# A change to a kernel

A Trainium2 kernel in raw Bass. Each change is traced through the code before it is run; then its result is given, and at the end why.

## The inputs

From the reference program:

~~~python
D_MODEL = 2048
BATCH = 1
SEQ = 256
DEPTH = 2
MIX = D_MODEL
D_MLA = MIX // 2
D_CONV = MIX - D_MLA
N_HEADS = 8
NOPE_DIM = 128
ROPE_DIM = 64
V_DIM = D_MLA // N_HEADS
QK_DIM = NOPE_DIM + ROPE_DIM
Q_LORA = 512
KV_LORA = 256
ROPE_THETA = 10000.0
Q_BLOCK = 128
CONV_K = 31
IN_COLS = Q_LORA + KV_LORA + ROPE_DIM + D_MLA + 2 * D_CONV + D_CONV
EPS = 1e-6
DEPTH_2 = 1
GRID_W = 64
D_MIX = D_MODEL
NH_A = 4
DH_A = D_MIX // 2 // NH_A
W_A = NH_A * DH_A
NH_B = 8
DH_B = (D_MIX - W_A) // NH_B
W_B = NH_B * DH_B
CHUNK = 64
WIN_ROWS_MAX = 8
WIN_COLS = 16
D_FF = ((8 * D_MODEL // 3 + 255) // 256) * 256
CONV_W = 3
N_MOD = 6
N_GATES = 4 * NH_A
IN_SIZES = (W_A, W_A, W_A, W_A, N_GATES, W_B, W_B, W_B)
IN_COLS_2 = sum(IN_SIZES)
IN_SPLITS = tuple(int(s) for s in np.cumsum(IN_SIZES)[:-1])
_drawn_inputs = setup_inputs
def setup_inputs(seed=0):
    out = dict(first_inputs(seed))
    for name, value in second_inputs(seed + 1).items():
        if name != "x":
            out[name + "_2"] = value
    return out
def setup_inputs(seed=0):
    import zlib
    import numpy as np
    out = dict(_drawn_inputs(seed))
    spreads = {}
    factors = {'ada_b': 2.794,
     'q_lat_g': 8.0,
     'kv_lat_g': 3.987,
     'q_norm_g': 8.0,
     'k_norm_g': 8.0,
     'glu_b': 8.0,
     'dw_b': 5.653,
     'conv_ln_g': 3.042,
     'conv_ln_b': 8.0,
     'b_pw': 5.612,
     'g_norm1_2': 8.0,
     'g_head_a_2': 45.2,
     'rpb_2': 8.0,
     'g_norm2_2': 8.0,
     'conv_b_2': 23.698,
     'g_final_2': 8.595}
    for name, (base, spread) in spreads.items():
        noise = np.random.default_rng([zlib.crc32(name.encode()), seed]).standard_normal(out[name].shape)
        drawn = base * np.exp(spread * noise) if base else spread * noise
        out[name] = __import__('jax').numpy.asarray(drawn.astype(out[name].dtype))
    for name, factor in factors.items():
        out[name] = (out[name] * factor).astype(out[name].dtype)
    return out
~~~

## The kernel

This version passes the check below. Parts that the changes do not touch are left out, as marked.

~~~python
from contextlib import ExitStack
import math
import concourse.bass as bass
from concourse import mybir
F32 = mybir.dt.float32
F32R = mybir.dt.float32r
I32 = mybir.dt.int32
ALU = mybir.AluOpType
ACT = mybir.ActivationFunctionType
AX_X = mybir.AxisListType.X
P = 128
T = 256
TT = T // P
DM = 2048
KT = DM // P
LAYERS = 2
NH = 8
NOPE, ROPE, QLORA, KVLORA = 128, 64, 512, 256
QK = NOPE + ROPE
HALF = ROPE // 2
DC = 1024
CT = DC // P
TAPS = 31
NHA, DHA = 4, 256
DFF = 5632
FT = DFF // P
GRID = 64
ROWS = T // GRID
WIN_ROWS, WIN_COLS = 8, 16
EPS = 1e-6
FAR = -1e30
CB = 256
UK = 8
UNIT = UK * CB
RAW, PARTS = 4, 2
GROUP = 2048
PAD = 2 * GRID - 1
ROPE_THETA = 10000.0
ROUND = 1.5 * 2.0 ** 23
PI_IN = 3.1415925
TWO_PI = (6.28125, 1.93500518798828125e-3, 3.01991598195675e-7)
class Product:
    def __init__(self, name, weights, blocks, cols, units, body, kind, hi, lo, col, ada=None):
        self.name, self.weights, self.blocks, self.cols = name, weights, blocks, cols
        self.units, self.body, self.kind, self.hi, self.lo = units, body, kind, hi, lo
        self.col, self.ada = col, ada
        self.u0 = self.b0 = 0
    def unit(self, i, k, u):
        per = self.body * len(self.units)
        fixed = self.u0 + k * len(self.units) + u
        return i * per + fixed, fixed
def program(nc, a, out):
    ctx = ExitStack()
    base = -(-nc.sbuf_base // 32) * 32
    with ctx:
        def at(name, kb, shape, dt=F32):
            return nc.alloc_sbuf_tensor_at(name, shape, dt, offset=base + int(kb * 1024))
        def sem(name):
            return ctx.enter_context(nc.semaphore(name))
        def bank(name):
            return ctx.enter_context(nc.psum_tensor(name, [P, 512], F32))
# ... lines 62 to 65 left out
        h_hi = at("h_hi", 80, [P, KT, T], F32R)
        h_lo = at("h_lo", 96, [P, KT, T], F32R)
        un_hi = at("un_hi", 80, [P, CT, T], F32R)
        un_lo = at("un_lo", 88, [P, CT, T], F32R)
# ... lines 70 to 86 left out
        pos_i = at("pos_i", 118 + 704 / 1024, [P, TT], I32)
        pos_f = at("pos_f", 118 + 736 / 1024, [P, TT])
        W0 = 118.75
        ada_raw = at("ada_raw", W0, [P, 2, GROUP])
        ada_acc = at("ada_acc", W0 + 16, [P, GROUP])
        causal = at("causal", W0 + 24, [P, TT, T])
        g_qk = at("g_qk", W0 + 26, [P, LAYERS, 2, QK])
# ... lines 94 to 102 left out
        UW = TAPS - 1 + T
# ... lines 104 to 155 left out
        G_hi = at("G_hi", W0, [P, FT, T], F32R)
        G_lo = at("G_lo", W0 + 44, [P, FT, T], F32R)
# ... lines 158 to 164 left out
        rpb_pad = nc.dram_tensor("rpb_pad", [NH * (2 * WIN_ROWS - 1), PAD], F32).ap()
        w_loaded = [sem(f"w_loaded{s}") for s in range(RAW)]
        g_free = [sem("g_free0"), sem("g_free1")]
        ada_loaded = [sem("ada_loaded0"), sem("ada_loaded1")]
        w_hi_done = sem("w_hi_done")
        w_split = sem("w_split")
        w_used = sem("w_used")
        ada_used = sem("ada_used")
        const_loaded = sem("const_loaded")
        x_loaded = sem("x_loaded")
        c_loaded = sem("c_loaded")
        ident_zero = sem("ident_zero")
# ... lines 177 to 179 left out
        silu_done = sem("silu_done")
# ... lines 181 to 235 left out
        gate_bias_loaded = sem("gate_bias_loaded")
        sel_done = sem("sel_done")
        glu_tap = sem("glu_tap")
        full = [(0, UK), (UK, UK)]
        prods = []
        def product(*args, **kw):
            g = Product(*args, **kw)
            if prods:
                g.u0 = prods[-1].u0 + prods[-1].blocks * len(prods[-1].units)
                g.b0 = prods[-1].b0 + prods[-1].blocks
            prods.append(g)
            return g
        def plain(start):
            return lambda i, k, B: start + (i * B + k) * CB
        O_ROPE, O_GATE = QLORA + KVLORA, QLORA + KVLORA + ROPE
        O_U, O_CG = O_GATE + DC, O_GATE + 3 * DC
        G = {}
        for l in range(LAYERS):
            wi = a["w_in"][l]
            G["lat", l] = product("lat", wi, 3, CB, full, 3, "a", h_hi, h_lo, plain(0))
            G["krope", l] = product("krope", wi, 1, ROPE, full, 1, "b", h_hi, h_lo, plain(O_ROPE))
            G["u", l] = product("u", wi, 8, CB, full, 2, "a", h_hi, h_lo,
                                lambda i, k, B: O_U + i * CB + (1 - k) * DC, ada=(2 + 3 * l, 0, 2))
            G["gate", l] = product("gate", wi, 4, CB, full, 2, "a", h_hi, h_lo, plain(O_GATE),
                                   ada=(3 + 3 * l, 0, 2))
            G["cgate", l] = product("cgate", wi, 4, CB, full, 2, "a", h_hi, h_lo, plain(O_CG),
                                    ada=(3 + 3 * l, 8, 2))
            G["pw", l] = product("pw", a["w_pw"][l], 4, CB, [(0, 8)], 4, "a", un_hi, un_lo, plain(0))
            G["q", l] = product("q", a["w_q_up"][l], 4, 2 * QK, [(0, 4)], 4, "b",
                                lat_hi[:, 0:4, :], lat_lo[:, 0:4, :],
                                lambda i, k, B: (i * B + k) * 2 * QK)
            G["kv", l] = product("kv", a["w_kv_up"][l], 8, CB, [(0, 2)], 4, "b",
                                 lat_hi[:, 4:6, :], lat_lo[:, 4:6, :], plain(0))
            G["out", l] = product("out", a["w_out"][l], 8, CB, full, 2, "a", h_hi, h_lo, plain(0),
                                  ada=(4 + 3 * l, 0, 2))
        w2 = a["w_in_2"][0]
        O_KA, O_VA, O_OA, O_G = DC, 2 * DC, 3 * DC, 4 * DC
        O_QB = O_G + 4 * NHA
        G["qb"] = product("qb", w2, 4, CB, full, 2, "a", h_hi, h_lo, plain(O_QB), ada=(8, 0, 2))
        G["kb"] = product("kb", w2, 4, CB, full, 2, "a", h_hi, h_lo, plain(O_QB + DC), ada=(8, 8, 2))
        G["vb"] = product("vb", w2, 4, CB, full, 2, "b", h_hi, h_lo, plain(O_QB + 2 * DC))
        G["qa"] = product("qa", w2, 4, CB, full, 2, "a", h_hi, h_lo, plain(0), ada=(9, 0, 2))
        G["ka"] = product("ka", w2, 4, CB, full, 2, "a", h_hi, h_lo, plain(O_KA), ada=(9, 8, 2))
        G["va"] = product("va", w2, 4, CB, full, 2, "b", h_hi, h_lo, plain(O_VA), ada=(10, 0, 2))
        G["oa"] = product("oa", w2, 4, CB, full, 2, "a", h_hi, h_lo, plain(O_OA), ada=(10, 8, 2))
        G["mg"] = product("mg", w2, 1, 4 * NHA, full, 1, "b", h_hi, h_lo, plain(O_G))
        G["out2"] = product("out2", a["w_out_2"][0], 8, CB, full, 2, "a", h_hi, h_lo, plain(0),
                            ada=(11, 0, 2))
        G["up"] = product("up", a["w_up_2"][0], 2 * FT // 2, CB, full, 2, "a", h_hi, h_lo,
                          lambda i, k, B: i * CB + (1 - k) * DFF)
        G["down"] = product("down", a["w_down_2"][0], 8, CB,
                            [(k, min(UK, FT - k)) for k in range(0, FT, UK)], 2, "a", G_hi, G_lo,
                            plain(0))
        after = {id(g): n for g, n in zip(prods, prods[1:] + [None])}
        PA, PB, PC = 236, 348, 476
# ... lines 291 to 303 left out
        USE = {n: i for i, n in enumerate(uses)}
        def stat_write(pe, use):
            if USE[use]:
                pe.wait_ge(stat_read, USE[use])
        def stat_wait(e, use):
            e.wait_ge(stat_ready, USE[use] + 1)
        X_TR, PAR_TR, QK_TR, Y_TR = 0, 8, [11, 27], 43
# ... lines 311 to 315 left out
        par_sources.append([a["g_head_a_2"][0], a["g_norm2_2"][0], a["g_final_2"], a["conv_b_2"][0], a["conv_w_2"][0, 0]])
        par_sources.append([a["conv_w_2"][0, 1], a["conv_w_2"][0, 2]])
        n_const = sum(len(v) for v in par_sources) + 3 * LAYERS + 2
        def bodies(e, g, step):
            n = g.blocks // g.body
            if n > 1:
                with e.Fori(0, n) as i:
                    for k in range(g.body):
                        step(i, k)
            else:
                for k in range(g.body):
                    step(0, k)
        def ahead(e, g, prep, finish):
            n = g.blocks // g.body
            follower = after[id(g)]
            def one(i, k, last):
                if k + 1 < g.body:
                    prep(g, i, k + 1)
                elif not last:
                    prep(g, i + 1, 0)
                elif follower is not None and len(follower.units) <= PARTS:
                    prep(follower, 0, 0)
                finish(i, k)
                if last and follower is not None and len(follower.units) > PARTS:
                    prep(follower, 0, 0)
            if n > 1:
                with e.Fori(0, n - 1) as i:
                    for k in range(g.body):
                        one(i, k, False)
            for k in range(g.body):
                one(n - 1, k, k == g.body - 1)
        def wait_loaded(e, g, i, k, u):
            per, fixed = g.body * len(g.units), g.unit(0, k, u)[1]
            e.wait_ge(w_loaded[fixed % RAW], i * (16 * per // RAW) + 16 * (fixed // RAW + 1))
        def wait_full(e, g, i, k):
            e.wait_ge(w_used, g.unit(i, k, len(g.units) - 1)[0] + 1)
        def wait_out(e, g):
            for p in range(2):
                e.wait_ge(g_free[p], 2 * ((g.b0 + g.blocks + 1 - p) // 2))
        def half(g, k, q):
            cols = T if g.kind == "a" else g.cols
            return banks_g[(g.b0 + k) % 2][q][:, 0:cols]
        def freed(ins, g, k):
            ins.then_inc(g_free[(g.b0 + k) % 2], 1)
        def wait_read(e, g, i, k, q):
            e.wait_ge(g_free[(g.b0 + k) % 2], i * g.body + (2 * ((g.b0 + k) // 2) + q + 1))
        def tile_of(t, i, k, q, B, first=0):
            return t[:, bass.ds(i * (2 * B) + (2 * k + q + first), 1), :].rearrange("p a b -> p (a b)")
        def col_of(t, i, k, q, B, first):
            return t[:, bass.ds(i * (2 * B) + (2 * k + q + first), 1)]
        def ada_parts(g, i, k):
            if g.ada is not None:
                n, m0, per = g.ada
                for s in range(per):
                    fixed = m0 + per * k + s
                    yield n, i * (per * g.body) + fixed, i * (per * g.body // 2), fixed
        block = ctx.enter_context(nc.Block())
        @block.sync
        def _(sp):
            def ada_load(n, m, slot):
                w, grp, _ = groups[n]
                src = w.rearrange("(p m) n -> p m n", m=KT)[:, bass.ds(m, 1), grp * GROUP:(grp + 1) * GROUP]
                sp.dma_start(ada_raw[:, slot:slot + 1, :], src).then_inc(ada_loaded[slot], 16)
            def load(g, i, k):
                for u, (k0, nk) in enumerate(g.units):
                    n, fixed = g.unit(i, k, u)
                    if fixed >= RAW:
                        sp.wait_ge(w_split, n - RAW + 1)
                    src = g.weights.rearrange("(k p) n -> p k n", p=P)[
                        :, k0:k0 + nk, bass.ds(g.col(i, k, g.body), g.cols)]
                    dst = w_raw[:, fixed % RAW, 0:nk * g.cols].rearrange("p (k n) -> p k n", k=nk)
                    sp.dma_start(dst, src).then_inc(w_loaded[fixed % RAW], 16)
                for n, m, _, fixed in ada_parts(g, i, k):
                    sp.wait_ge(ada_used, m + 17 * n)
                    ada_load(n, m, fixed % 2)
            for n in range(2):
                for m in range(KT):
                    if n or m >= 2:
                        sp.wait_ge(ada_used, 17 * n + m)
                    ada_load(n, m, m % 2)
            for g in prods:
                if g is G["up"]:
                    load(g, 0, 0)
                    n = g.blocks // g.body
                    with sp.Fori(0, n - 1) as i:
                        load(g, i, 1)
                        load(g, i + 1, 0)
                    load(g, n - 1, 1)
                else:
                    bodies(sp, g, lambda i, k: load(g, i, k))
            for b in range(8):
                sp.wait_ge(tr_read, Y_TR + b + 1)
                t, c = b // 4, b % 4
                sp.dma_start(out[0, t * P:(t + 1) * P, c * 512:(c + 1) * 512],
                             y_tok[:, t, c * 512:(c + 1) * 512]).then_inc(stored, 16)
            sp.wait_ge(stored, 16 * 8)
        @block.gpsimd
        def _(pool):
            steps = [0]
            def link(ins):
                steps[0] += 1
                ins.then_inc(pool_step, 1)
                pool.wait_ge(pool_step, steps[0])
            pool.memset(ident[:], 0.0).then_inc(ident_zero, 1)
            pool.wait_ge(ident_zero, 1)
            pool.affine_select(out=ident[:], in_=ident[:], compare_op=ALU.not_equal, fill=1.0, base=0,
                               pattern=[[-1, P]], channel_multiplier=1).then_inc(ident_done, 1)
            pool.memset(eps_t[:], EPS)
            pool.memset(ones[:], 1.0).then_inc(ones_done, 1)
            link(pool.memset(causal[:], 0.0))
            for t in range(TT):
                ins = pool.affine_select(out=causal[:, t, :], in_=causal[:, t, :], compare_op=ALU.is_ge,
                                         fill=FAR, base=P * t, pattern=[[-1, T]], channel_multiplier=1)
            ins.then_inc(mask_done, 1)
            wait_out(pool, G["out", LAYERS - 1])
            link(pool.memset(lower[:], 0.0))
            for t in range(TT):
                ins = pool.affine_select(out=lower[:, t, :], in_=lower[:, t, :], compare_op=ALU.is_ge,
                                         fill=FAR, base=-P * t, pattern=[[1, T]], channel_multiplier=-1)
            ins.then_inc(mask_done, 1)
            nrow = NH * (2 * WIN_ROWS - 1)
            link(pool.memset(zrow[:], 0.0))
            pool.dma_start(rpb_pad, zrow[0:nrow, 0:PAD]).then_inc(pad_stored, 16)
            pool.wait_ge(pad_stored, 16)
            mid = GRID - WIN_COLS
            pool.dma_start(rpb_pad[:, mid:mid + 2 * WIN_COLS - 1],
                           a["rpb_2"][0].rearrange("h r c -> (h r) c")).then_inc(pad_stored, 16)
            pool.wait_ge(pad_stored, 32)
            for r in range(ROWS):
                g0 = GRID * (r % 2)
                for h in range(NH):
                    src = bass.AP(rpb_pad.tensor, (h * (2 * WIN_ROWS - 1) + WIN_ROWS - 1 - r) * PAD,
                                  [[1, GRID], [PAD, ROWS], [1, GRID]])
                    pool.dma_start(bias[g0:g0 + GRID, r // 2, h], src).then_inc(bias_loaded, 16)
            pool.wait_ge(bias_loaded, 16 * ROWS * NH)
            every = bias[:].rearrange("p t h r c -> p (t h r) c")
            nv, near, outer = 2 * NH * ROWS, WIN_COLS // 2, GRID - WIN_COLS
            for g0 in range(0, P, GRID):
                left = every[g0:g0 + GRID, :, 0:outer]
                link(pool.affine_select(out=left, in_=left, compare_op=ALU.is_ge, fill=FAR,
                                        base=near - (GRID - 1), pattern=[[0, nv], [1, outer]],
                                        channel_multiplier=1))
                right = every[g0:g0 + GRID, :, WIN_COLS:GRID]
                ins = pool.affine_select(out=right, in_=right, compare_op=ALU.is_ge, fill=FAR,
                                        base=(GRID - 1) + near - 1 - WIN_COLS,
                                        pattern=[[0, nv], [-1, outer]], channel_multiplier=-1)
                ins.then_inc(bias_masked, 1)
            wait_out(pool, G["mg"])
            link(pool.memset(sel[:], 0.0))
            link(pool.affine_select(out=sel[:], in_=sel[:], compare_op=ALU.not_equal, fill=1.0, base=0,
                                    pattern=[[-1, NHA], [0, P]], channel_multiplier=1))
            pool.dma_start(g_bias[:], a["b_gates_2"][0].rearrange("(k r) -> r k", r=NHA),
                           allow_slow_non_contiguous=True).then_inc(gate_bias_loaded, 16)
            pool.memset(one_row[:], 1.0).then_inc(sel_done, 1)
        @block.scalar
        def _(act):
            steps = [0]
            def link(ins):
                steps[0] += 1
                ins.then_inc(act_step, 1)
                act.wait_ge(act_step, steps[0])
# ... lines 477 to 494 left out
            def tr_copy(n, dst):
                act.wait_ge(tr_ready, n + 1)
                sz = 1
                for d in dst.shape[1:]:
                    sz *= d
                src = ring3[n % 3][0:dst.shape[0], 0:sz]
                if len(dst.shape) == 3:
                    src = src.rearrange("p (a b) -> p a b", b=dst.shape[2])
                act.activation(dst, src, ACT.Copy).then_inc(tr_read, 1)
            for b in range(8):
                tr_copy(X_TR + b, xT[:, 2 * b:2 * b + 2, :])
# ... lines 506 to 508 left out
            act.wait_ge(rope_reduced, 1)
            act.activation(sinT[:], wrap[:, 0], ACT.Sin)
            act.activation(cosT[:], wrap[:, 1], ACT.Sin).then_inc(rope_done, 1)
            def prep(g, i, k):
                for u, (k0, nk) in enumerate(g.units):
                    n, fixed = g.unit(i, k, u)
                    if fixed >= PARTS:
                        act.wait_ge(w_used, n - PARTS + 1)
                    wait_loaded(act, g, i, k, u)
                    sz = nk * g.cols
                    act.activation(w_hi[:, fixed % PARTS, 0:sz], w_raw[:, fixed % RAW, 0:sz],
                                   ACT.Copy).then_inc(w_hi_done, 1)
            def none(i, k):
                pass
            def halves(g, dst, func, bias_of=None, view=lambda x: x):
                def finish(i, k):
                    wait_full(act, g, i, k)
                    for q in range(2):
                        kw = {} if bias_of is None else {"bias": bias_of(i, k, q)}
                        freed(act.activation(dst(i, k, q), view(half(g, k, q)), func, **kw), g, k)
                ahead(act, g, prep, finish)
            def norm(r, buf, shift):
                if r == 0:
                    act.wait_ge(tr_read, X_TR + 8)
                else:
                    wait_out(act, [G["out", 0], G["out", 1], G["out2"], G["down"]][r - 1])
                for j in range(4):
                    act.activation(buf[:, 4 * j:4 * j + 4, :], xT[:, 4 * j:4 * j + 4, :],
                                   ACT.Square).then_inc(sq_ready, 1)
                stat_wait(act, f"norm{r}")
                act.activation(rstd[:, 0, :], stat[:, 0:T], ACT.Sqrt, scale=1.0 / DM,
                               bias=eps_t[:]).then_inc(stat_read, 1)
                if shift is not None:
                    for t in range(KT):
                        act.wait_ge(t_ready, KT * r + t + 1)
                        act.activation(h_hi[:, t, :], buf[:, t, :], ACT.Identity,
                                       bias=mod[:, shift, t:t + 1]).then_inc(h_hi_ready, 1)
            def attention(at_, lg, pt):
                def exps(n):
                    act.wait_ge(max_ready, n + 1)
                    s = n % 2
                    for t in range(TT):
                        ins = act.activation(lg[:, s, t, :], lg[:, s, t, :], ACT.Exp, bias=negmax[:, s, t:t + 1],
                                             accum_out=sums[:, s, t:t + 1])
                    ins.then_inc(exp_ready, 1)
                exps(NH * at_)
                for h in range(NH):
# ... lines 556 to 559 left out
                    act.activation(pt[:, n % 2], bankT[:].rearrange("p (t q) -> p t q", t=TT),
                                   ACT.Copy).then_inc(pt_out, 1)
            def split_mix(n, src):
                for j in range(4):
                    act.activation(h_hi[:, 4 * j:4 * j + 4, :], src[:, 4 * j:4 * j + 4, :],
                                   ACT.Copy).then_inc(mix_hi_done, 1)
            prep(prods[0], 0, 0)
            for l in range(LAYERS):
# ... lines 568 to 573 left out
                def gate_of_u(i, k, g=g, l=l, p0=p0):
                    if k == 1:
                        return
                    wait_full(act, g, i, k)
                    wait_read(act, g, i - 1, 1, 1)
                    for q in range(2):
                        ins = act.activation(sig[:, q, :], half(g, k, q), ACT.Sigmoid,
                                             bias=par[:, bass.ds(i * 2 + p0 + 78 + q, 1)])
                        freed(ins, g, k)
# ... lines 583 to 602 left out
                link(ins)
                act.activation(un_hi[:], conv[:], ACT.Copy).then_inc(un_hi_done, 1)
                ahead(act, G["pw", l], prep, none)
                halves(G["q", l], lambda i, k, q: q_tok[:, q, 2 * k:2 * k + 2, :], ACT.Copy,
                       view=lambda x: x.rearrange("p (h d) -> p h d", h=2))
                g = G["kv", l]
                def kv_out(i, k, g=g):
                    wait_full(act, g, i, k)
                    for q in range(2):
                        src = half(g, k, q)
                        act.activation(k_tok[:, q, bass.ds(i * g.body + k, 1), 0:NOPE].rearrange("p a b -> p (a b)"),
                                       src[:, 0:NOPE], ACT.Copy)
                        freed(act.activation(v_tok[:, q, bass.ds(i * (g.body * P) + k * P, P)],
                                             src[:, NOPE:2 * NOPE], ACT.Copy), g, k)
# ... lines 617 to 625 left out
                act.wait_ge(o_read, NH * (l + 1))
                wait_out(act, G["pw", l])
                split_mix(l, mixsrc)
                ahead(act, G["out", l], prep, none)
            norm(2, scr2, 6)
            flip = lambda x: x.rearrange("p (r c) -> p r c", c=GRID)
            halves(G["qb"], lambda i, k, q: flip(tile_of(qbT, i, k, q, 2))[:, :, ::-1], ACT.Copy, view=flip)
            halves(G["kb"], lambda i, k, q: tile_of(kbT, i, k, q, 2), ACT.Copy)
# ... lines 634 to 636 left out
            halves(G["qa"], lambda i, k, q: tile_of(qaT, i, k, q, 2), ACT.Copy)
            halves(G["ka"], lambda i, k, q: tile_of(kaT, i, k, q, 2), ACT.Copy)
            halves(G["va"], lambda i, k, q: va_tok[:, q, bass.ds(i * (2 * CB) + k * CB, CB)], ACT.Copy)
            halves(G["oa"], lambda i, k, q: tile_of(oaT, i, k, q, 2), ACT.Sigmoid)
# ... lines 641 to 673 left out
            def glu_act(i, k, g=g):
                for q in range(2):
                    if k == 0:
                        wait_read(act, g, i, 0, q)
                        act.activation(glu[:, q, :], glu[:, q, :], ACT.Gelu,
                                       bias=par[:, bass.ds(i * 2 + PB + 40 + q, 1)]).then_inc(glu_out, 1)
                    else:
                        wait_read(act, g, i, 1, q)
                        act.activation(tile_of(G_hi, i, 0, q, 1), glu[:, q, :], ACT.Copy).then_inc(G_hi_done, 1)
            ahead(act, g, prep, glu_act)
            ahead(act, G["down"], prep, none)
# ... lines 685 to 688 left out
        def _(dve):
            steps = [0]
            def link(ins):
                steps[0] += 1
                ins.then_inc(dve_step, 1)
                dve.wait_ge(dve_step, steps[0])
            def ada_zero(n):
                ada_zeroed = dve.memset(ada_acc[:], 0.0)
                ada_zeroed.then_inc(ada_used, 1)
            def ada_add(n, m, slot, load_count):
                dve.wait_ge(ada_loaded[slot], load_count)
                dve.wait_ge(ada_used, m + 17 * n + 1)
                dve.scalar_tensor_tensor(out=ada_acc[:], in0=ada_raw[:, slot, :],
                                         scalar=c_act[:, 0 if n < 6 else 1, bass.ds(m, 1)],
                                         in1=ada_acc[:], op0=ALU.mult, op1=ALU.add).then_inc(ada_used, 1)
            def mod_out(n):
                stat_wait(dve, f"mod{n}")
                b = groups[n][2]
                ins = dve.tensor_tensor(mod[:, n, :], stat[:, 0:KT], par[:, b:b + KT], ALU.add)
                ins.then_inc(stat_read, 1)
                dve.wait_ge(stat_read, USE[f"mod{n}"] + 1)
            def ada_start(n):
                ada_zero(n)
                for m in range(KT):
                    ada_add(n, m, m % 2, 16 * ((KT * n + m) // 2 + 1))
            def prep(g, i, k):
                for u, (k0, nk) in enumerate(g.units):
                    n, fixed = g.unit(i, k, u)
                    dve.wait_ge(w_hi_done, n + 1)
                    sz = nk * g.cols
                    dve.tensor_tensor(w_lo[:, fixed % PARTS, 0:sz], w_raw[:, fixed % RAW, 0:sz],
                                      w_hi[:, fixed % PARTS, 0:sz].bitcast(F32), ALU.subtract).then_inc(w_split, 1)
            def through(g, finish=None):
                def both(i, k):
                    for n, m, half_i, fixed in ada_parts(g, i, k):
                        ada_add(n, m, fixed % 2, half_i * 16 + 16 * ((KT * n + fixed) // 2 + 1))
                    if finish is not None:
                        finish(i, k)
                if g.ada is not None and g.ada[1] == 0:
                    ada_zero(g.ada[0])
                ahead(dve, g, prep, both)
            def norm(r, buf, gain, scale, shift):
                if scale is not None:
                    link(dve.scalar_tensor_tensor(out=gainA[:], in0=mod[:, scale, :], scalar=1.0,
                                                  in1=par[:, gain:gain + KT], op0=ALU.add, op1=ALU.mult))
                    per_tile = gainA[:]
                else:
                    per_tile = par[:, gain:gain + KT]
                dve.wait_ge(stat_read, USE[f"norm{r}"] + 1)
                link(dve.reciprocal(rstd[:, 0, :], rstd[:, 0, :]))
                for t in range(KT):
                    ins = dve.scalar_tensor_tensor(out=buf[:, t, :], in0=xT[:, t, :], scalar=per_tile[:, t:t + 1],
                                                   in1=rstd[:, 0, :], op0=ALU.mult, op1=ALU.mult)
                    ins.then_inc(t_ready, 1)
                if shift is not None:
                    for t in range(KT):
                        dve.wait_ge(h_hi_ready, KT * r + t + 1)
                        dve.scalar_tensor_tensor(out=h_lo[:, t, :], in0=buf[:, t, :], scalar=mod[:, shift, t:t + 1],
                                                 in1=h_hi[:, t, :].bitcast(F32), op0=ALU.add,
                                                 op1=ALU.subtract).then_inc(h_ready, 1)
            def attention(at_, lg, scale, mask_of, finish):
                def soft(h):
                    n = NH * at_ + h
                    dve.wait_ge(scores_ready, n + 1)
                    s = n % 2
                    link(dve.scalar_tensor_tensor(out=lg[:, s], in0=bankS[:].rearrange("p (t k) -> p t k", t=TT),
                                                  scalar=scale, in1=mask_of(h), op0=ALU.mult, op1=ALU.add))
                    link(dve.reduce_max(negmax[:, s, :], lg[:, s], AX_X))
                    dve.tensor_scalar(negmax[:, s, :], negmax[:, s, :], -1.0, None, ALU.mult).then_inc(max_ready, 1)
                def normalise(h):
                    n = NH * at_ + h
                    dve.wait_ge(exp_ready, n + 1)
                    s = n % 2
                    link(dve.reciprocal(rsums[:, s, :], sums[:, s, :]))
                    for t in range(TT):
                        ins = dve.tensor_scalar(lg[:, s, t, :], lg[:, s, t, :], rsums[:, s, t:t + 1], None, ALU.mult)
                    ins.then_inc(p_ready, 1)
                def output(h):
                    dve.wait_ge(o_ready, NH * at_ + h + 1)
                    finish(h).then_inc(o_read, 1)
                soft(0)
                for h in range(NH):
# ... lines 771 to 775 left out
                output(NH - 1)
            def split_mix(n, src):
                for j in range(4):
                    dve.wait_ge(mix_hi_done, 4 * n + j + 1)
                    dve.tensor_tensor(h_lo[:, 4 * j:4 * j + 4, :], src[:, 4 * j:4 * j + 4, :],
                                      h_hi[:, 4 * j:4 * j + 4, :].bitcast(F32), ALU.subtract).then_inc(mix_ready, 1)
            def residual(g, n):
                def finish(i, k):
                    wait_full(dve, g, i, k)
                    for q in range(2):
                        x = tile_of(xT, i, k, q, 2)
                        ins = dve.scalar_tensor_tensor(out=x, in0=half(g, k, q), scalar=col_of(mod[:, n, :], i, k, q, 2, 0),
                                                       in1=x, op0=ALU.mult, op1=ALU.add)
                        freed(ins, g, k)
                return finish
# ... lines 791 to 805 left out
            link(dve.tensor_tensor(turns, turns, cosT[:], ALU.add))
            dve.tensor_scalar(turns, turns, PI_IN, -PI_IN, ALU.min, ALU.max).then_inc(rope_reduced, 1)
            dve.wait_ge(tr_read, PAR_TR + 3)
            mod_out(0)
# ... lines 810 to 819 left out
                def value_of_u(i, k, g=g, l=l, p0=p0):
                    if k == 0:
                        return
                    wait_full(dve, g, i, k)
                    wait_read(dve, g, i, 0, 1)
                    for q in range(2):
                        dst = u_pad[:, bass.ds(i * 2 + q, 1), TAPS - 1:UW].rearrange("p a b -> p (a b)")
                        ins = dve.scalar_tensor_tensor(out=dst, in0=half(g, k, q),
                                                       scalar=par[:, bass.ds(i * 2 + p0 + 70 + q, 1)],
                                                       in1=sig[:, q, :], op0=ALU.add, op1=ALU.mult)
                        freed(ins, g, k)
# ... lines 831 to 872 left out
                def pw_out(i, k, g=g, p0=p0):
                    wait_full(dve, g, i, k)
                    for q in range(2):
                        c = 2 * k + q
                        freed(dve.scalar_tensor_tensor(out=cgate[:, c, :], in0=half(g, k, q),
                                                       scalar=par[:, p0 + 110 + c:p0 + 111 + c], in1=cgate[:, c, :],
                                                       op0=ALU.add, op1=ALU.mult), g, k)
# ... lines 880 to 944 left out
            for h in range(NHA):
# ... lines 946 to 955 left out
                for d in range(2):
# ... lines 957 to 967 left out
                    dve.wait_ge(num_read, n + 1)
                dve.tensor_tensor(hA[:, 2 * h:2 * h + 2, :], hA[:, 2 * h:2 * h + 2, :], htmp[:], ALU.add).then_inc(hA_done, 1)
                dve.wait_ge(hA_done, h + 1)
            dve.wait_ge(stat_read, USE[f"hA{NHA - 1}"] + 1)
# ... lines 972 to 982 left out
            def glu_dve(i, k, g=g):
                wait_full(dve, g, i, k)
                for q in range(2):
                    if k == 0:
                        src, acc = half(g, k, q), glu[:, q, :]
                        w = [par[:, bass.ds(i * 2 + first + q, 1)] for first in (PB + 84, PC, PC + FT)]
                        dve.tensor_scalar(acc, src, w[1], None, ALU.mult).then_inc(glu_tap, 1)
                        dve.wait_ge(glu_tap, i * 4 + 2 * q + 1)
                        dve.scalar_tensor_tensor(out=acc[:, 1:T], in0=src[:, 0:T - 1], scalar=w[0], in1=acc[:, 1:T],
                                                 op0=ALU.mult, op1=ALU.add).then_inc(glu_tap, 1)
                        dve.wait_ge(glu_tap, i * 4 + 2 * q + 2)
                        ins = dve.scalar_tensor_tensor(out=acc[:, 0:T - 1], in0=src[:, 1:T], scalar=w[2],
# ... lines 995 to 1000 left out
                if k == 1:
                    for q in range(2):
                        dve.wait_ge(G_hi_done, i * 2 + q + 1)
                        dve.tensor_tensor(tile_of(G_lo, i, 0, q, 1), glu[:, q, :],
                                          tile_of(G_hi, i, 0, q, 1).bitcast(F32), ALU.subtract).then_inc(G_ready, 1)
                    dve.wait_ge(G_ready, i * 2 + 2)
            through(g, glu_dve)
# ... lines 1008 to 1010 left out
        def _(pe):
            def multiply(g, ready=None):
                def step(i, k):
                    b = g.b0 + k
                    if b >= 2:
                        pe.wait_ge(g_free[b % 2], i * g.body + 2 * (b // 2))
                    for u, (k0, nk) in enumerate(g.units):
                        n, fixed = g.unit(i, k, u)
# ... lines 1019 to 1035 left out
            def summed(use, tiles, cols=T):
                stat_write(pe, use)
                for n, x in enumerate(tiles):
                    last = pe.matmul(stat[:, 0:cols], ones[:], x, start=(n == 0), stop=(n == len(tiles) - 1))
                last.then_inc(stat_ready, 1)
            def reduce_mod(n):
                pe.wait_ge(ada_used, 17 * (n + 1))
                stat_write(pe, f"mod{n}")
                for t in range(KT):
                    last = pe.matmul(stat[:, t:t + 1], ada_acc[:, t * P:(t + 1) * P], ones[:, 0:1], start=True, stop=True)
                last.then_inc(stat_ready, 1)
            def norm(r, buf):
                stat_write(pe, f"norm{r}")
                for t in range(KT):
                    if t % 4 == 0:
                        pe.wait_ge(sq_ready, 4 * r + t // 4 + 1)
                    last = pe.matmul(stat[:, 0:T], ones[:], buf[:, t, :], start=(t == 0), stop=(t == KT - 1))
                last.then_inc(stat_ready, 1)
            def tr_bank(n):
                if n >= 3:
                    pe.wait_ge(tr_read, n - 2)
                return ring3[n % 3]
            def attention(at_, scores, v_of, lg, pt):
                def score(h):
                    if h:
                        pe.wait_ge(max_ready, NH * at_ + h)
                    scores(h).then_inc(scores_ready, 1)
# ... lines 1063 to 1141 left out
                def scores(h):
                    for t in range(TT):
                        o = bankS[:, t * T:(t + 1) * T]
                        pe.matmul(o, qnT[:, h, t * P:(t + 1) * P], knT[:, h, :], start=True, stop=False)
                        last = pe.matmul(o, qrT[:, h, t * P:(t + 1) * P], krT[:, h, :],
                                         start=False, stop=True)
                    return last
# ... lines 1149 to 1159 left out
            def scores2(h):
                for t in range(TT):
                    last = pe.matmul(bankS[:, t * T:(t + 1) * T], qbT[:, h, t * P:(t + 1) * P], kbT[:, h, :],
                                     start=True, stop=True)
                return last
# ... lines 1165 to 1235 left out
_INS = ["x", "c", "positions", "ada_w", "ada_b", "norm_g", "w_in", "q_lat_g", "w_q_up", "kv_lat_g", "w_kv_up",
# ... lines 1237 to 1239 left out
def kernel(**inputs):
# ... lines 1241 to 1246 left out
    a = {n[3:]: nc.dram_tensor(n, v.shape, mybir.dt.from_np(v.dtype), kind="ExternalInput").ap()
         for n, v in arrays.items()}
    out = nc.dram_tensor("out_0", (1, T, DM), F32, kind="ExternalOutput").ap()
# ... lines 1250 to 1253 left out
~~~

## The check

Each version is built for the chip and then run in the instruction-level simulator with its race detector on. The run must end, and the outputs must be finite and agree with the reference within bounds. A version can fail by a data race, a semaphore race, a deadlock, NaN or inf, wrong values, a read of memory that it has not written, or a refusal by the build. The simulator fills memory that was never written with NaN and refuses most reads of bytes that still belong to an earlier tile. The race detector takes semaphore waits and drains, with what follows from them, as order. Queue order serves between TensorE's matmuls and transposes, except in the row-tile case below; on another engine it does not order a compute instruction's write after an earlier compute instruction's read, whatever the distance. It also counts as data races, when nothing orders them, two engines on one PSUM bank and 32-partition quadrant, reads included; two matmuls from different row tiles of one tiling mode into one bank and quadrant; and two Pool instructions in which different Q7 cores both read or both write the same 16 partitions, the cores being counted from each operand's start partition. A wait on an engine's compute instruction covers its earlier compute instructions. Most reads of SBUF or PSUM bytes last written under another tensor's name are refused, padding included.

## Change 1, to the kernel above

~~~diff
--- before.py
+++ after.py
@@ -30,10 +30,13 @@
 EPS = 1e-6
 FAR = -1e30
 CB = 256
-UK = 8
+UK = 4
 UNIT = UK * CB
-RAW, PARTS = 4, 2
+RAW, PARTS = 8, 4
 GROUP = 2048
+AC = 1024
+AU = KT * GROUP // AC
+ASLOTS = 4
 PAD = 2 * GRID - 1
 ROPE_THETA = 10000.0
 ROUND = 1.5 * 2.0 ** 23
@@ -87,7 +90,7 @@
         pos_i = at("pos_i", 118 + 704 / 1024, [P, TT], I32)
         pos_f = at("pos_f", 118 + 736 / 1024, [P, TT])
         W0 = 118.75
-        ada_raw = at("ada_raw", W0, [P, 2, GROUP])
+        ada_raw = at("ada_raw", W0, [P, ASLOTS, AC])
         ada_acc = at("ada_acc", W0 + 16, [P, GROUP])
         causal = at("causal", W0 + 24, [P, TT, T])
         g_qk = at("g_qk", W0 + 26, [P, LAYERS, 2, QK])
@@ -165,7 +168,7 @@
         rpb_pad = nc.dram_tensor("rpb_pad", [NH * (2 * WIN_ROWS - 1), PAD], F32).ap()
         w_loaded = [sem(f"w_loaded{s}") for s in range(RAW)]
         g_free = [sem("g_free0"), sem("g_free1")]
-        ada_loaded = [sem("ada_loaded0"), sem("ada_loaded1")]
+        ada_loaded = [sem(f"ada_loaded{s}") for s in range(ASLOTS)]
         w_hi_done = sem("w_hi_done")
         w_split = sem("w_split")
         w_used = sem("w_used")
@@ -236,7 +239,7 @@
         gate_bias_loaded = sem("gate_bias_loaded")
         sel_done = sem("sel_done")
         glu_tap = sem("glu_tap")
-        full = [(0, UK), (UK, UK)]
+        full = [(k, UK) for k in range(0, KT, UK)]
         prods = []
         def product(*args, **kw):
             g = Product(*args, **kw)
@@ -255,36 +258,36 @@
             G["lat", l] = product("lat", wi, 3, CB, full, 3, "a", h_hi, h_lo, plain(0))
             G["krope", l] = product("krope", wi, 1, ROPE, full, 1, "b", h_hi, h_lo, plain(O_ROPE))
             G["u", l] = product("u", wi, 8, CB, full, 2, "a", h_hi, h_lo,
-                                lambda i, k, B: O_U + i * CB + (1 - k) * DC, ada=(2 + 3 * l, 0, 2))
+                                lambda i, k, B: O_U + i * CB + (1 - k) * DC, ada=(2 + 3 * l, 0))
             G["gate", l] = product("gate", wi, 4, CB, full, 2, "a", h_hi, h_lo, plain(O_GATE),
-                                   ada=(3 + 3 * l, 0, 2))
+                                   ada=(3 + 3 * l, 0))
             G["cgate", l] = product("cgate", wi, 4, CB, full, 2, "a", h_hi, h_lo, plain(O_CG),
-                                    ada=(3 + 3 * l, 8, 2))
-            G["pw", l] = product("pw", a["w_pw"][l], 4, CB, [(0, 8)], 4, "a", un_hi, un_lo, plain(0))
-            G["q", l] = product("q", a["w_q_up"][l], 4, 2 * QK, [(0, 4)], 4, "b",
+                                    ada=(3 + 3 * l, 16))
+            G["pw", l] = product("pw", a["w_pw"][l], 4, CB, full[0:2], 4, "a", un_hi, un_lo, plain(0))
+            G["q", l] = product("q", a["w_q_up"][l], 4, 2 * QK, [(0, 2), (2, 2)], 4, "b",
                                 lat_hi[:, 0:4, :], lat_lo[:, 0:4, :],
                                 lambda i, k, B: (i * B + k) * 2 * QK)
-            G["kv", l] = product("kv", a["w_kv_up"][l], 8, CB, [(0, 2)], 4, "b",
+            G["kv", l] = product("kv", a["w_kv_up"][l], 8, CB, [(0, 2)], 8, "b",
                                  lat_hi[:, 4:6, :], lat_lo[:, 4:6, :], plain(0))
             G["out", l] = product("out", a["w_out"][l], 8, CB, full, 2, "a", h_hi, h_lo, plain(0),
-                                  ada=(4 + 3 * l, 0, 2))
+                                  ada=(4 + 3 * l, 0))
         w2 = a["w_in_2"][0]
         O_KA, O_VA, O_OA, O_G = DC, 2 * DC, 3 * DC, 4 * DC
         O_QB = O_G + 4 * NHA
-        G["qb"] = product("qb", w2, 4, CB, full, 2, "a", h_hi, h_lo, plain(O_QB), ada=(8, 0, 2))
-        G["kb"] = product("kb", w2, 4, CB, full, 2, "a", h_hi, h_lo, plain(O_QB + DC), ada=(8, 8, 2))
+        G["qb"] = product("qb", w2, 4, CB, full, 2, "a", h_hi, h_lo, plain(O_QB), ada=(8, 0))
+        G["kb"] = product("kb", w2, 4, CB, full, 2, "a", h_hi, h_lo, plain(O_QB + DC), ada=(8, 16))
         G["vb"] = product("vb", w2, 4, CB, full, 2, "b", h_hi, h_lo, plain(O_QB + 2 * DC))
-        G["qa"] = product("qa", w2, 4, CB, full, 2, "a", h_hi, h_lo, plain(0), ada=(9, 0, 2))
-        G["ka"] = product("ka", w2, 4, CB, full, 2, "a", h_hi, h_lo, plain(O_KA), ada=(9, 8, 2))
-        G["va"] = product("va", w2, 4, CB, full, 2, "b", h_hi, h_lo, plain(O_VA), ada=(10, 0, 2))
-        G["oa"] = product("oa", w2, 4, CB, full, 2, "a", h_hi, h_lo, plain(O_OA), ada=(10, 8, 2))
+        G["qa"] = product("qa", w2, 4, CB, full, 2, "a", h_hi, h_lo, plain(0), ada=(9, 0))
+        G["ka"] = product("ka", w2, 4, CB, full, 2, "a", h_hi, h_lo, plain(O_KA), ada=(9, 16))
+        G["va"] = product("va", w2, 4, CB, full, 2, "b", h_hi, h_lo, plain(O_VA), ada=(10, 0))
+        G["oa"] = product("oa", w2, 4, CB, full, 2, "a", h_hi, h_lo, plain(O_OA), ada=(10, 16))
         G["mg"] = product("mg", w2, 1, 4 * NHA, full, 1, "b", h_hi, h_lo, plain(O_G))
         G["out2"] = product("out2", a["w_out_2"][0], 8, CB, full, 2, "a", h_hi, h_lo, plain(0),
-                            ada=(11, 0, 2))
+                            ada=(11, 0))
         G["up"] = product("up", a["w_up_2"][0], 2 * FT // 2, CB, full, 2, "a", h_hi, h_lo,
                           lambda i, k, B: i * CB + (1 - k) * DFF)
         G["down"] = product("down", a["w_down_2"][0], 8, CB,
-                            [(k, min(UK, FT - k)) for k in range(0, FT, UK)], 2, "a", G_hi, G_lo,
+                            [(k * FT // 12, (k + 1) * FT // 12 - k * FT // 12) for k in range(12)], 2, "a", G_hi, G_lo,
                             plain(0))
         after = {id(g): n for g, n in zip(prods, prods[1:] + [None])}
         PA, PB, PC = 236, 348, 476
@@ -330,11 +333,11 @@
             follower = after[id(g)]
             def one(i, k, last):
                 if k + 1 < g.body:
-                    prep(g, i, k + 1)
+                    prep(g, i, k + 1, (g, i, k))
                 elif not last:
-                    prep(g, i + 1, 0)
+                    prep(g, i + 1, 0, (g, i, k))
                 elif follower is not None and len(follower.units) <= PARTS:
-                    prep(follower, 0, 0)
+                    prep(follower, 0, 0, (g, i, k))
                 finish(i, k)
                 if last and follower is not None and len(follower.units) > PARTS:
                     prep(follower, 0, 0)
@@ -363,18 +366,18 @@
             return t[:, bass.ds(i * (2 * B) + (2 * k + q + first), 1), :].rearrange("p a b -> p (a b)")
         def col_of(t, i, k, q, B, first):
             return t[:, bass.ds(i * (2 * B) + (2 * k + q + first), 1)]
-        def ada_parts(g, i, k):
-            if g.ada is not None:
-                n, m0, per = g.ada
-                for s in range(per):
-                    fixed = m0 + per * k + s
-                    yield n, i * (per * g.body) + fixed, i * (per * g.body // 2), fixed
+        def ada_piece(g, i, k, u):
+            n, j0 = g.ada
+            fixed = j0 + k * len(g.units) + u
+            per = g.body * len(g.units)
+            return n, i * per + fixed, i * (per // 2) + fixed // 2, fixed, i * (per // ASLOTS) + ((AU * n + fixed) // ASLOTS + 1)
         block = ctx.enter_context(nc.Block())
         @block.sync
         def _(sp):
-            def ada_load(n, m, slot):
+            def ada_load(n, m, fixed):
                 w, grp, _ = groups[n]
-                src = w.rearrange("(p m) n -> p m n", m=KT)[:, bass.ds(m, 1), grp * GROUP:(grp + 1) * GROUP]
+                slot, c0 = fixed % ASLOTS, grp * GROUP + fixed % 2 * AC
+                src = w.rearrange("(p m) n -> p m n", m=KT)[:, bass.ds(m, 1), c0:c0 + AC]
                 sp.dma_start(ada_raw[:, slot:slot + 1, :], src).then_inc(ada_loaded[slot], 16)
             def load(g, i, k):
                 for u, (k0, nk) in enumerate(g.units):
@@ -385,14 +388,15 @@
                         :, k0:k0 + nk, bass.ds(g.col(i, k, g.body), g.cols)]
                     dst = w_raw[:, fixed % RAW, 0:nk * g.cols].rearrange("p (k n) -> p k n", k=nk)
                     sp.dma_start(dst, src).then_inc(w_loaded[fixed % RAW], 16)
-                for n, m, _, fixed in ada_parts(g, i, k):
-                    sp.wait_ge(ada_used, m + 17 * n)
-                    ada_load(n, m, fixed % 2)
+                    if g.ada is not None:
+                        n, j, m, fixed, _ = ada_piece(g, i, k, u)
+                        sp.wait_ge(ada_used, j + ((AU + 1) * n - ASLOTS + 2))
+                        ada_load(n, m, fixed)
             for n in range(2):
-                for m in range(KT):
-                    if n or m >= 2:
-                        sp.wait_ge(ada_used, 17 * n + m)
-                    ada_load(n, m, m % 2)
+                for j in range(AU):
+                    if n or j >= ASLOTS:
+                        sp.wait_ge(ada_used, (AU + 1) * n + j - ASLOTS + 2)
+                    ada_load(n, j // 2, j)
             for g in prods:
                 if g is G["up"]:
                     load(g, 0, 0)
@@ -509,7 +513,7 @@
             act.wait_ge(rope_reduced, 1)
             act.activation(sinT[:], wrap[:, 0], ACT.Sin)
             act.activation(cosT[:], wrap[:, 1], ACT.Sin).then_inc(rope_done, 1)
-            def prep(g, i, k):
+            def prep(g, i, k, beside=None):
                 for u, (k0, nk) in enumerate(g.units):
                     n, fixed = g.unit(i, k, u)
                     if fixed >= PARTS:
@@ -695,12 +699,13 @@
             def ada_zero(n):
                 ada_zeroed = dve.memset(ada_acc[:], 0.0)
                 ada_zeroed.then_inc(ada_used, 1)
-            def ada_add(n, m, slot, load_count):
-                dve.wait_ge(ada_loaded[slot], load_count)
-                dve.wait_ge(ada_used, m + 17 * n + 1)
-                dve.scalar_tensor_tensor(out=ada_acc[:], in0=ada_raw[:, slot, :],
+            def ada_add(n, j, m, fixed, rounds):
+                slot, acc = fixed % ASLOTS, ada_acc[:, fixed % 2 * AC:(fixed % 2 + 1) * AC]
+                dve.wait_ge(ada_loaded[slot], rounds * 16)
+                dve.wait_ge(ada_used, j + (AU + 1) * n)
+                dve.scalar_tensor_tensor(out=acc, in0=ada_raw[:, slot, :],
                                          scalar=c_act[:, 0 if n < 6 else 1, bass.ds(m, 1)],
-                                         in1=ada_acc[:], op0=ALU.mult, op1=ALU.add).then_inc(ada_used, 1)
+                                         in1=acc, op0=ALU.mult, op1=ALU.add).then_inc(ada_used, 1)
             def mod_out(n):
                 stat_wait(dve, f"mod{n}")
                 b = groups[n][2]
@@ -709,24 +714,24 @@
                 dve.wait_ge(stat_read, USE[f"mod{n}"] + 1)
             def ada_start(n):
                 ada_zero(n)
-                for m in range(KT):
-                    ada_add(n, m, m % 2, 16 * ((KT * n + m) // 2 + 1))
-            def prep(g, i, k):
+                for j in range(AU):
+                    ada_add(n, j, j // 2, j, (AU * n + j) // ASLOTS + 1)
+            def prep(g, i, k, beside=None):
+                pieces = 0 if beside is None or beside[0].ada is None else len(beside[0].units)
                 for u, (k0, nk) in enumerate(g.units):
                     n, fixed = g.unit(i, k, u)
                     dve.wait_ge(w_hi_done, n + 1)
                     sz = nk * g.cols
                     dve.tensor_tensor(w_lo[:, fixed % PARTS, 0:sz], w_raw[:, fixed % RAW, 0:sz],
                                       w_hi[:, fixed % PARTS, 0:sz].bitcast(F32), ALU.subtract).then_inc(w_split, 1)
+                    if u < pieces:
+                        ada_add(*ada_piece(*beside, u))
+                for u in range(len(g.units), pieces):
+                    ada_add(*ada_piece(*beside, u))
             def through(g, finish=None):
-                def both(i, k):
-                    for n, m, half_i, fixed in ada_parts(g, i, k):
-                        ada_add(n, m, fixed % 2, half_i * 16 + 16 * ((KT * n + fixed) // 2 + 1))
-                    if finish is not None:
-                        finish(i, k)
                 if g.ada is not None and g.ada[1] == 0:
                     ada_zero(g.ada[0])
-                ahead(dve, g, prep, both)
+                ahead(dve, g, prep, finish if finish is not None else lambda i, k: None)
             def norm(r, buf, gain, scale, shift):
                 if scale is not None:
                     link(dve.scalar_tensor_tensor(out=gainA[:], in0=mod[:, scale, :], scalar=1.0,
@@ -1039,7 +1044,7 @@
                     last = pe.matmul(stat[:, 0:cols], ones[:], x, start=(n == 0), stop=(n == len(tiles) - 1))
                 last.then_inc(stat_ready, 1)
             def reduce_mod(n):
-                pe.wait_ge(ada_used, 17 * (n + 1))
+                pe.wait_ge(ada_used, (AU + 1) * (n + 1))
                 stat_write(pe, f"mod{n}")
                 for t in range(KT):
                     last = pe.matmul(stat[:, t:t + 1], ada_acc[:, t * P:(t + 1) * P], ones[:, 0:1], start=True, stop=True)
~~~

### Trace

1. Hunks, in order.
   - Constants: `UK` 8→4, `RAW, PARTS` 4,2→8,4, and new `AC = 1024`, `AU = 32`, `ASLOTS = 4`.
   - `ada_raw` becomes `[P, 4, 1024]`.
   - `ada_loaded` becomes four semaphores.
   - `full` becomes four units of 4 k-tiles.
   - Products: the `ada` tuples lose `per` and start at 0 or 16; `pw` and `q` get two units, `kv` gets body 8, `down` gets 12 units.
   - `ahead` passes a `beside` triple to `prep`.
   - `ada_piece` replaces `ada_parts`.
   - SP: one ada piece is loaded after each weight unit, with new `ada_used` waits; the two starting groups load 32 pieces each.
   - ACT `prep` takes an unused argument.
   - DVE: `ada_add` works on half of `ada_acc` with a new wait; `ada_start` runs 32 adds; `prep` interleaves the adds; `through` loses `both`.
   - PE: `reduce_mod` waits for 33 per group.

2. Space and shapes. `ada_raw` was 2·2048·4 = 16384 bytes and is now 4·1024·4 = 16384 bytes, so `ada_acc` at `W0 + 16` still begins where it ends. A unit is now 4·256 = 1024 elements. `q` uses 2·384 = 768, and a `down` unit has 3 or 4 tiles (44·k/12), at most 1024. The `w_raw` declaration is left out; if it follows `RAW` and `UNIT`, its total is unchanged (8·1024 = 4·2048).

3. Do weight slots keep a fixed number inside loops? `wait_loaded` uses `16 * per // RAW` per trip, so `per` must divide by 8 where the trip count exceeds one. Bodies of 2 with four units give 8, and `down` gives 24. `lat` (12), `krope` (4), `pw` (8), `q` (8), `kv` (8, now one trip) and `mg` (4) have one trip each. This closes by arithmetic, as does the `PARTS` modulus of 4.

4. Piece numbering. For `u`, trip i, block k, unit u: `fixed = 4k + u`, `j = 8i + fixed`, `m = 4i + fixed // 2`, rounds `2i + (32n + fixed)//4 + 1`. At i=3, k=1, u=3: j=31, m=15, slot 3, rounds 6+16n/2... recomputed: 6 + (32n+7)//4 + 1 = 8n + 8. The eighth load of slot 3 in group n is number 8n+8, so it agrees. `fixed % 2` equals `j % 2`, so SP's column half and DVE's accumulator half match.

5. Reuse of an `ada_raw` slot. SP waits `ada_used >= j + (33n - 2)`. Group n counts one memset and 32 adds from 33n, so add j-4 is complete at 33n + 1 + (j-3) = 33n + j - 2. For j ≥ 4 that is exact. For j < 4 of a later group, the earlier holder is add 28+j of group n-1, complete at 33(n-1) + 1 + 29 + j = 33n - 3 + j. The wait asks one more than needed. As protection of data it closes; its liveness is taken up in step 8.

6. Dependence between adds. `ada_add` has
   `dve.wait_ge(ada_used, j + (AU + 1) * n)`
   Add j reads and rewrites the half last written by add j-2. Adds up to j-2 are counted at 33n + 1 + (j-1) = 33n + j, so for j ≥ 2 the wait covers it. For j=1 the value is 33n + 1, which the memset's increment supplies. For j=0 the value is 33n, which is the count before the group's own memset. Does anything else order add 0 after `dve.memset(ada_acc[:], 0.0)`?

7. First trip, n=0, in `ada_start(0)`. The memset is issued with `.then_inc(ada_used, 1)`. Then `ada_add(0, 0, 0, 0, 1)` waits `ada_loaded[0] >= 16` and `ada_used >= 0`. The second is always true. The first comes from SP's load of piece 0, which has no wait in front of it for n=0 and j<4, so it says nothing of the memset. The `scalar_tensor_tensor` then reads and writes `ada_acc[:, 0:1024]`, bytes the memset writes. Both are on VectorE, and the removed `+ 1` in `m + 17 * n + 1` was the wait that covered the memset. The Trainium skill's VectorE page says that the drain between two Vector instructions does not make a same-engine read after write safe, and asks for a semaphore. The check grants queue order to TensorE only. The read and the overwrite are therefore unordered against the memset, on every schedule, in group 0. No `link` or other wait stands between the two. In `ada_start`, add 1 does wait for one increment, but it comes after add 0.

8. Liveness of the interleaved adds at `u` → `gate` in layer 0 (groups 2 and 3). In `ahead`, the last block of `u` calls `prep(follower, 0, 0, (g, i, k))`, since `gate` has 4 units and `PARTS` is 4. DVE prepares gate unit 0, then add 28, gate unit 1, add 29, and so on. After add 28 `ada_used` is 66 + 1 + 29 = 96. SP in `load(gate, 0, 0)` loads weight unit 0, then waits `0 + (99 - 2)` = 97 before it loads weight unit 1. The count 97 needs add 29, which stands behind DVE's `w_hi_done` wait for gate unit 1, and ACT's `prep` needs SP's load of that unit. SP, ACT and DVE wait on each other in a ring. This rests on `u` passing through `ahead` on DVE; its call is in left-out lines, but `value_of_u` is written for `through`. It lies well after group 0's start.

9. Remaining places. `reduce_mod` waits 33(n+1), all 32 adds and the memset. The new operands of `ada_add` are SBUF fp32 slices of 1024 with a `[P, 1]` scalar, legal on VectorE. ACT's `prep` ignores `beside`. `down` has 12 units > `PARTS`, so its first `prep` follows `finish`, as the branch for long followers provides. `multiply` and `step` are partly left out, and nothing is concluded about them.

10. Weighing. Two faults stand: the unordered memset and first add on `ada_acc`, met at the first modulation group, and the SP/ACT/DVE ring at the start of `gate`. The first is met much earlier in the run and is certain by the detector's rule, so the forecast is a data race; a hang is the alternative if same-queue order of a read after a write were granted.

Verdict before the run: it fails with a data race (chance of passing: 3 in 100).

### Result

The version failed with a data race.

~~~text
RaceCondition: Single-core race (core 0)
READ(ada_acc_77) without proper synchronization with prior op WRITE(ada_acc_77) which is DVE instruction #1, but this READ is only synchronized with DVE instructions through #0.
Prior Instruction I-5790 : DVE Memset wait:S[silu_done]>=1 out=[dt.float32@ada_acc_77_set:[[2048, 128], [1, 2048]]] mode=Const constant=0  update:S[ada_used]++1
Current Instruction I-5793 : DVE TensorScalarPtr wait:S[ada_used]>=0 out=[dt.float32@ada_acc_77_set:[[2048, 128], [1, 1024]]] in=[dt.float32@ada_raw_76_set:[[4096, 128], [1, 1024]], dt.float32@c_act_68_set:[[32, 128], [1, 1]], dt.float32@ada_acc_77_set:[[2048, 128], [1, 1024]]] op0=AluOpType.mult reverse0=False op1=AluOpType.add reverse1=False apply_transpose=False is_tensor_scalar_addr=False is_scalar_tensor_tensor=True is_tensor_tensor_scan=False negate_second_output=False  update:S[ada_used]++1
~~~

## Trying a fix

Steps 6 and 7 found it: I-5790 is the memset, I-5793 add 0, and `ada_used` >= 0 orders neither on `ada_acc_77`. Step 8's ring would be next. The repair tried here waits on the memset and lets one `ada_used` formula fit every piece: the memset leaves that count.

~~~diff
--- before.py
+++ after.py
@@ -391,10 +391,10 @@
                     if g.ada is not None:
                         n, j, m, fixed, _ = ada_piece(g, i, k, u)
-                        sp.wait_ge(ada_used, j + ((AU + 1) * n - ASLOTS + 2))
+                        sp.wait_ge(ada_used, j + (AU * n - ASLOTS + 1))
                         ada_load(n, m, fixed)
             for n in range(2):
                 for j in range(AU):
                     if n or j >= ASLOTS:
-                        sp.wait_ge(ada_used, (AU + 1) * n + j - ASLOTS + 2)
+                        sp.wait_ge(ada_used, AU * n + j - ASLOTS + 1)
                     ada_load(n, j // 2, j)
             for g in prods:
@@ -699,9 +699,10 @@
             def ada_zero(n):
                 ada_zeroed = dve.memset(ada_acc[:], 0.0)
-                ada_zeroed.then_inc(ada_used, 1)
+                link(ada_zeroed)
             def ada_add(n, j, m, fixed, rounds):
                 slot, acc = fixed % ASLOTS, ada_acc[:, fixed % 2 * AC:(fixed % 2 + 1) * AC]
                 dve.wait_ge(ada_loaded[slot], rounds * 16)
-                dve.wait_ge(ada_used, j + (AU + 1) * n)
+                if n or j > 1:
+                    dve.wait_ge(ada_used, j + (AU * n - 1))
                 dve.scalar_tensor_tensor(out=acc, in0=ada_raw[:, slot, :],
                                          scalar=c_act[:, 0 if n < 6 else 1, bass.ds(m, 1)],
@@ -1045,5 +1046,5 @@
                 last.then_inc(stat_ready, 1)
             def reduce_mod(n):
-                pe.wait_ge(ada_used, (AU + 1) * (n + 1))
+                pe.wait_ge(ada_used, AU * (n + 1))
                 stat_write(pe, f"mod{n}")
                 for t in range(KT):
~~~

`link` waits for the memset before add 0. Add j then waits for 32n + j - 1 adds, through j-2, and SP for 32n + j - 3, through the slot's previous holder, across group borders too. At `gate` piece 0 SP asks 93, which add 28 supplies, so the ring opens. The risk is a left-out use of `ada_used` or `dve_step` with the old count, or a hidden fault in left-out `multiply` lines; neither looks likely. Chance of passing: 80 in 100.

The patched version passed the check.

The pass confirms the counts as patched: no race on `ada_acc` and no hang; the patched version was not run on a chip. It cures the fault: `link` holds VectorE until the memset has finished, the order add 0 needs, and adds j-1 and j, on different halves, still need not wait for each other. Nothing of the change is given up. No run tested the new counts in SP apart from the `link`, so the ring is not shown by a run.

## Why change 1 failed

The check takes semaphore waits and drains as order on VectorE, not queue order, so a first add needs one of them that covers the memset of its own group. Before the change `m + 17 * n + 1` did so for m=0. Chip: unclear. The Trainium skill's VectorE page says the drain does not make a same-engine read after write safe, but its measured stale `tensor_copy` case is the writer's last ≈32 bf16 columns. Add 0 reads columns 0 to 1023 of 2048, far from that tail.

The trace in hindsight. Step 7 decided it, and it holds: a wait for 0 in group 0, with the memset's increment uncounted. The same slip stood at the first add of group 1, where 33 is reached before that group's memset finishes. Step 8's ring also recounts: `ada_used` stands at 96 after add 28 of group 2, SP waits for 97, and add 29 sits behind weight unit 1. No run reached it, and it leaned on a left-out call of `through` for `u`.

To carry over. When the constant in a counting wait is lowered to let neighbours overlap, recount the first use in each group: here some wait before the first add, its own or another as in `link`, must still cover the memset that clears its accumulator.
